# A change to a kernel

A Trainium2 kernel in raw Bass. Each change is traced through the code before it is run; then its result is given, and at the end why.

## The inputs

From the reference program:

~~~python
D_MODEL = 1024
BATCH = 1
SEQ = 512
DEPTH = 4
CHUNK = 64
N_MIXERS = 3
CONV_A_WIDTH = 31
CONV_C_WIDTH = 3
SGU_BLOCK = 128
SGU_HEADS = 8
SGU_WIDTH = 2 * D_MODEL
SGU_GROUP = SGU_WIDTH // SGU_HEADS
D_FF = -(-8 * D_MODEL // (3 * 256)) * 256
D_PLE = 256
ALPHA = (2 * DEPTH) ** 0.25
BETA = (8 * DEPTH) ** -0.25
LN_EPS = 1e-5
N_A = (DEPTH + 2) // 3
N_B = (DEPTH + 1) // 3
N_C = DEPTH // 3
kernel_name = "interleaved_conv_sgu_shortconv_deepnorm_trunk"
_drawn_inputs = setup_inputs
def setup_inputs(seed: int = 0) -> dict:
    key = jax.random.key(seed)
    ks = jax.random.split(key, 32)
    f32 = jnp.float32
    def nrm(k, shape, scale):
        return jax.random.normal(k, shape, f32) * scale
    D, E = D_MODEL, SGU_WIDTH
    return {
        "x": nrm(ks[0], (BATCH, SEQ, D), 1.0),
        "p": nrm(ks[1], (DEPTH, BATCH, SEQ, D_PLE), 1.0),
        "a_w_pw1": nrm(ks[2], (N_A, D, 2 * D), D ** -0.5),
        "a_b_pw1": nrm(ks[3], (N_A, 2 * D), 0.02),
        "a_w_dw": nrm(ks[4], (N_A, CONV_A_WIDTH, D), CONV_A_WIDTH ** -0.5),
        "a_b_dw": nrm(ks[5], (N_A, D), 0.02),
        "a_ln_g": 1.0 + nrm(ks[6], (N_A, D), 0.02),
        "a_ln_b": nrm(ks[7], (N_A, D), 0.02),
        "a_w_pw2": nrm(ks[8], (N_A, D, D), BETA * D ** -0.5),
        "b_w_in": nrm(ks[9], (N_B, D, 2 * E), D ** -0.5),
        "b_b_in": nrm(ks[10], (N_B, 2 * E), 0.02),
        "b_ln_g": 1.0 + nrm(ks[11], (N_B, E), 0.02),
        "b_ln_b": nrm(ks[12], (N_B, E), 0.02),
        "b_w_s": nrm(ks[13], (N_B, SGU_HEADS, SGU_BLOCK, SGU_BLOCK), SGU_BLOCK ** -0.5),
        "b_b_s": 1.0 + nrm(ks[14], (N_B, SGU_HEADS, SGU_BLOCK), 0.02),
        "b_w_out": nrm(ks[15], (N_B, E, D), BETA * E ** -0.5),
        "c_w_in": nrm(ks[16], (N_C, D, 3 * D), D ** -0.5),
        "c_w_conv": nrm(ks[17], (N_C, CONV_C_WIDTH, D), CONV_C_WIDTH ** -0.5),
        "c_w_out": nrm(ks[18], (N_C, D, D), BETA * D ** -0.5),
        "ln1_g": 1.0 + nrm(ks[19], (DEPTH, D), 0.02),
        "ln1_b": nrm(ks[20], (DEPTH, D), 0.02),
        "ln2_g": 1.0 + nrm(ks[21], (DEPTH, D), 0.02),
        "ln2_b": nrm(ks[22], (DEPTH, D), 0.02),
        "ffn_w_gate": nrm(ks[23], (DEPTH, D, D_FF), D ** -0.5),
        "ffn_w_up": nrm(ks[24], (DEPTH, D, D_FF), D ** -0.5),
        "ffn_w_down": nrm(ks[25], (DEPTH, D_FF, D), BETA * D_FF ** -0.5),
        "ple_w_gate": nrm(ks[26], (DEPTH, D, D), D ** -0.5),
        "ple_w_proj": nrm(ks[27], (DEPTH, D_PLE, D), D_PLE ** -0.5),
        "ple_norm_g": 1.0 + nrm(ks[28], (DEPTH, D), 0.02),
    }
def setup_inputs(seed=0):
    import zlib
    import numpy as np
    out = dict(_drawn_inputs(seed))
    spreads = {}
    factors = {'a_b_pw1': 8.0,
     'a_b_dw': 8.0,
     'a_ln_g': 54.896,
     'a_ln_b': 55.532,
     'b_b_in': 8.0,
     'b_ln_g': 64.0,
     'b_ln_b': 64.0,
     'b_b_s': 64.0,
     'ple_norm_g': 3.228,
     'ln1_g': 3.374,
     'ln1_b': 3.429,
     'ln2_g': 3.327,
     'ln2_b': 3.459}
    for name, (base, spread) in spreads.items():
        noise = np.random.default_rng([zlib.crc32(name.encode()), seed]).standard_normal(out[name].shape)
        drawn = base * np.exp(spread * noise) if base else spread * noise
        out[name] = __import__('jax').numpy.asarray(drawn.astype(out[name].dtype))
    for name, factor in factors.items():
        out[name] = (out[name] * factor).astype(out[name].dtype)
    return out
~~~

## The kernel

This version passes the check below. Parts that the changes do not touch are left out, as marked.

~~~python
from contextlib import ExitStack
import concourse.bass as bass
from concourse import mybir
ALU = mybir.AluOpType
ACT = mybir.ActivationFunctionType
F32 = mybir.dt.float32
F32R = mybir.dt.float32r
P = 128
BANK = 512
D_MODEL = 1024
SEQ = 512
DEPTH = 4
CHUNK = 64
X_PIECES = ((0, 1), (1, 1), (2, 2), (4, 2), (6, 2))
TAPS_A = 31
TAPS_C = 3
PHASES = 4
ROWS = P // PHASES
# ... lines 19 to 32 stand in the diff
D_FF = 2816
D_PLE = 256
ALPHA = (2 * DEPTH) ** 0.25
EPS = 1e-5
DT = D_MODEL // P
FT = D_FF // P
ET = SGU_WIDTH // P
TT = SEQ // P
PAD = TAPS_A - 1
UK = 2
RING = 6
TILES = 4
# ... lines 45 to 50 left out
PAIR_UNITS = 2
SPLIT_AT = 2 * PLAIN
WORK = 3
class Group:
    def __init__(self, stage, index, g, unit, units, mark):
        self.stage, self.index, self.g, self.unit, self.units, self.mark = stage, index, g, unit, units, mark
# ... lines 57 to 61 left out
    def end(self):
        return self.mark + self.units - 1 + TILES
class Stage:
    def __init__(self, kind, layer, k_tiles):
        self.kind, self.layer, self.k_tiles = kind, layer, k_tiles
        self.groups = []
        self.src0 = self.gate0 = self.prod0 = self.norm = self.apply = self.out0 = None
def plan():
    stages, freed = [], {}
    at = {"unit": 0, "g": 0, "mark": 0, "x": DT, "gate": 0, "prod": 0, "halves": 0, "apply": 0, "whole": 0, "pair": 0}
    def stage(kind, layer, k_tiles, n_groups, source=DT, skip=None, first=0):
# ... lines 73 to 75 left out
        s.gate0, s.prod0 = at["gate"], at["prod"]
# ... lines 77 to 114 left out
    def write(s, tiles=DT):
        s.out0 = at["x"]
        at["x"] += tiles
    for layer in range(DEPTH):
        width = DT
# ... lines 120 to 127 stand in the diff
            table_g = at["g"]
            freed[table_g] = ("rowsum_saved", 1)
# ... lines 130 to 134 left out
            for q, g in enumerate(s.mix_g):
                freed[g] = ("uf_ready", TILES * (q + 1))
# ... lines 137 to 161 left out
def trunk(nc, ins, out):
    stages, totals, freed = plan()
# ... lines 164 to 167 left out
    with ctx:
        base = [nc.sbuf_base]
# ... lines 170 to 173 left out
        def also(name, words, dt, at):
            return nc.alloc_sbuf_tensor_at(name, [P, words], dt, offset=at)
        raw, raw_at = sb("raw", RING * UK * BANK)
        w_lo = also("w_lo", RING * UK * BANK, F32R, raw_at)
        w_hi, hi_at = sb("w_hi", RING * UK * BANK, F32R)
        w_hi_f32 = also("w_hi_f32", RING * UK * BANK, F32, hi_at)
        xf, _ = sb("xf", DT * SEQ)
        a_hi, a_at = sb("a_hi", DT * SEQ, F32R)
# ... lines 182 to 188 stand in the diff
        tmp, tmp_at = sb("tmp", 6 * SEQ)
        sums_lo = also("sums_lo", 2 * SEQ, F32R, tmp_at + 4 * 4 * SEQ)
        mean, mean_at = sb("mean", SEQ)
        var, _ = sb("var", SEQ)
        mean_var = also("mean_var", 2 * SEQ, F32R, mean_at)
        pair_sums = also("pair_sums", 2 * SEQ, F32, mean_at)
        rstd, rstd_at = sb("rstd", SEQ)
        ysum = also("ysum", SEQ, F32R, rstd_at)
# ... lines 197 to 207 left out
        def tiles(t, m, n=1, width=SEQ):
            return t[:, m * width:(m + n) * width]
        def tile3(t, m, n, width=SEQ):
            return tiles(t, m, n, width).rearrange("p (n s) -> p n s", n=n)
        def many(ap, n):
            return ap.rearrange("p (o w) -> p o w", o=1).broadcast_to([P, n, ap.shape[1]])
        def bank(g, j, n=1):
            b = (g % 2) * TILES + j
            return psum[:, b * BANK:(b + n) * BANK]
# ... lines 217 to 225 left out
            return bank(g, 0, TILES).rearrange("p (h q n s) -> p h q n s", h=2, q=2, n=2)[:, :, q]
        def by_tiles(grp):
# ... lines 228 to 234 stand in the diff
        def by_halves(t, m):
            return tiles(t, m, 2).rearrange("p (n h s) -> p h n s", n=2, h=2)
        def gate_lo(m):
            return (h_hi, DT + m) if m < 6 else (h_lo, DT + m - 6)
        def norm_lo(s, m):
            return gate_lo(m) if s.kind == "ffn_out" else (a_lo, m)
        def normed_tile(s, m):
            return (h_f32, CONV_Y + m) if s.kind == "conv_in" else (xf, m)
# ... lines 243 to 245 left out
        def col(name, vec, m=0):
            c = ROW0[name] + vec * DT + m
            return prm[:, c:c + 1]
        HL = FT
        CONV_AT = 8 * SEQ
        CW = PAD + SEQ + 2
        conv_x = h_f32[:, CONV_AT:CONV_AT + DT * CW].rearrange("p (m s) -> p m s", m=DT)
        CONV_Y = HL + 8
        PROJ, PROJ_SQ = DT, 0
        V_BIAS, ROW_SUM, B_S, W_T, W_S = HL + 10, HL + 14, HL + 16, HL + 18, HL + 20
        def u_tile(f):
            return (8 + f, h_hi, 8 + f) if f < FT - 8 else (HL + 8 + f - (FT - 8), h_lo, 8 + f - (FT - 8))
        p_raw = tile3(a_f32, 2, 2).rearrange("p n s -> p (n s)")
        pt_hi, pt_lo = tiles(a_hi, 4, 2), tiles(a_hi, 6, 2)
# ... lines 260 to 294 stand in the diff
            h, n_v = SEGMENTS[i][1], SEQ // PHASES
            return (0, n_v) if h is None else (h * n_v // 2, n_v // 2)
        def segment_bank(s, i, r):
            return bank(s.taps_g + i % 2, r)[:, 0:segment_span(i)[1]]
        def moves(s, i, groups):
            n, (v0, n_v) = SEGMENTS[i][0], segment_span(i)
            y = by_phase(tiles(h_f32, CONV_Y + QUADS[n]))
            return [(rows(y, r)[:, PHASES - 1 - j, v0:v0 + n_v], rows(segment_bank(s, i, r), j))
                    for r in groups for j in range(PHASES)]
        HIGH, LOW = (2, 3), (0, 1)
        def moved(s, i):
# ... lines 306 to 319 stand in the diff
            hi, lo = (tiles(h_hi, at + 2 * c, 2) for at in (SUM_HI, SUM_LO))
            return hi, lo
        def sum_f32(c):
            return tiles(h_f32, SUM_LO + 2 * c, 2).rearrange("p (n s) -> p n s", n=TILES)
# ... lines 324 to 375 left out
        def hi_freed(u):
            for s in stages:
                if s.kind == "ffn_pairs" and 0 <= u - s.groups[-1].unit - PAIR_UNITS < RING:
                    end = s.groups[-1].unit + PAIR_UNITS
# ... lines 380 to 383 left out
        def sem(name):
            return ctx.enter_context(nc.semaphore(name))
# ... lines 386 to 388 left out
        pe_done = sem("pe_done")
# ... lines 390 to 392 left out
        prod_ready = sem("prod_ready")
# ... lines 394 to 399 left out
        pair_out = sem("pair_out")
# ... lines 401 to 409 left out
        z_ready = sem("z_ready")
        sq_ready = sem("sq_ready")
# ... lines 412 to 427 left out
        half_std = sem("half_std")
        half_norm = sem("half_norm")
# ... lines 430 to 447 stand in the diff
        rms_done = sem("rms_done")
# ... lines 449 to 464 left out
        rowsum_saved = sem("rowsum_saved")
        mix_done = sem("mix_done")
        uf_ready = sem("uf_ready")
# ... lines 468 to 473 left out
        const_ready = sem("const_ready")
# ... lines 475 to 482 left out
        dve_step = sem("dve_step")
# ... lines 484 to 490 stand in the diff
                self.eng, self.s, self.n = eng, s, 0
            def add(self, ins_):
                ins_.then_inc(self.s, 1)
                self.n += 1
# ... lines 495 to 521 left out
        def _(sp):
# ... lines 523 to 528 left out
            def parts_of(s, grp, k0):
                rows, whole = slice(k0, k0 + UK), slice(None)
# ... lines 531 to 553 left out
            def load_rows():
                n_dma = 0
                for name, n in ROW_LIST:
                    ap = ins[name]
                    ap = ap.rearrange("a b n -> (a b n)") if len(ap.shape) == 3 else ap.rearrange("a n -> (a n)")
                    rows = ap.rearrange("(r c) -> r c", c=P)
                    r, end = ROW0[name], ROW0[name] + n * DT
# ... lines 561 to 616 left out
        def _(pe):
# ... lines 618 to 634 left out
            def take_half(g):
                if g >= 2:
                    name, count = freed[g - 2]
# ... lines 638 to 645 left out
            def unit_by_k(s, grp, ku, waits, last=None, between=None):
                slot, by_token = (grp.unit + ku) % RING, s.kind == "sgu_v"
# ... lines 648 to 678 left out
            def unit_by_tile(s, grp, ku, waits):
                slot, by_token = (grp.unit + ku) % RING, s.kind == "sgu_v"
# ... lines 681 to 704 left out
            def centre(s):
                pe.wait_ge(moved_high, moved(s, CENTRE_IN - 1))
                pe.wait_ge(moved_low, moved(s, CENTRE_IN - 1))
                pe.wait_ge(ysum_ready, s.layer // 3 + 1)
                for h in range(2):
# ... lines 710 to 716 stand in the diff
                pe.wait_ge(conv_sums, 4 * (s.layer // 3) + 2 * h + 2)
                pe.matmul(hcol(half_bank(s, h, 1), h), ones[:, :], hcol(tiles(tmp, 4), h), start=True, stop=True)\
# ... lines 719 to 731 stand in the diff
                pe.wait_ge(pe_done, s.groups[-1].end())
                for i, (n, h) in enumerate(SEGMENTS):
                    if i < 2:
                        take_half(s.taps_g + i)
                    else:
                        pe.wait_ge(moved_high, moved(s, i - 2))
# ... lines 738 to 755 stand in the diff
                pe.wait_ge(y_ready, 2 * s.norm + h + 1)
# ... lines 757 to 788 left out
            def half_by_k(s, grp, ku, h, normed=None, between=None):
                slot = (grp.unit + ku) % RING
# ... lines 791 to 805 left out
            def half_by_tile(s, grp, ku, h, signal, normed=None):
                slot = (grp.unit + ku) % RING
# ... lines 808 to 936 left out
            def embed(s):
                name, count = freed[s.groups[0].g - 1]
# ... lines 939 to 1016 left out
        def _(act):
# ... lines 1018 to 1026 left out
            def split(u):
# ... lines 1028 to 1030 left out
                act.copy(hi_u[u % RING], raw_u[u % RING]).then_inc(hi_ready, 1)
            split_end = [0]
            def pair_hi(u):
# ... lines 1034 to 1037 left out
                act.copy(x_hi, raw_u[u % RING][:, HALF:4 * HALF]).then_inc(pair_x_hi, 1)
                act.wait_ge(pair_sums_ready, pair_count(u))
                act.copy(s_hi, sums).then_inc(hi_ready, 1)
                split_end[0] = u + 1
            def split_to(end):
                for u in range(split_end[0], min(end, totals["unit"])):
                    split(u)
                split_end[0] = max(end, split_end[0])
            act.copy(ones_r[:, :], ones[:, :]).then_inc(prm_ready, 1)
            act.wait_ge(first_landed, 32)
            act.copy(hi_u[0][:, 0:BANK], raw_u[0][:, 0:BANK]).then_inc(first_hi, 1)
            for m in range(DT):
                if m == 1:
                    act.wait_ge(raw_landed[0], 32)
                    act.copy(hi_u[0][:, BANK:2 * BANK], raw_u[0][:, BANK:2 * BANK]).then_inc(hi_ready, 1)
# ... lines 1053 to 1056 left out
                act.copy(tiles(h_hi, m), tiles(xf, m)).then_inc(x_hi_ready, 1)
            split_to(RING)
            act.wait_ge(prm_t_done, ROW_TILES)
            act.copy(prm[:, 0:N_ROWS], psum[:, TILES * BANK:TILES * BANK + N_ROWS]).then_inc(prm_ready, 1)
            act.wait_ge(prm_ready, 2)
            def load_silu():
                own.settle()
                own.add(act.activation(small[:, 121:122], ones[:, 0:1], ACT.Silu))
# ... lines 1065 to 1101 stand in the diff
                    .then_inc(centre_saved, 1)
            def conv_squares(s):
                z0 = Z_READY * (s.layer // 3)
                act.wait_ge(z_ready, z0 + 3)
                act.activation(tiles(tmp, 0, TILES), tiles(h_f32, CONV_Y, TILES), ACT.Square).then_inc(sq_ready, 1)
            def conv_square(s, m):
                act.wait_ge(z_ready, Z_READY * (s.layer // 3) + m)
                act.activation(square(m), tiles(h_f32, CONV_Y + m), ACT.Square).then_inc(sq_ready, 1)
            def conv_half_square(s, i):
                m, h = QUADS[SEGMENTS[i][0]], SEGMENTS[i][1]
                act.wait_ge(z_ready, Z_READY * (s.layer // 3) + i + 2)
                act.activation(hcol(square(m), h), hcol(tiles(h_f32, CONV_Y + m), h), ACT.Square).then_inc(sq_ready, 1)
            def embed(s, k):
                act.wait_ge(pt_done, 2 * s.layer + k + 1)
                act.copy(tiles(pt_hi, k), bank(s.groups[0].g + 1, k)).then_inc(pt_hi_ready, 1)
# ... lines 1117 to 1129 left out
            def half_moments(s, h):
# ... lines 1131 to 1133 left out
                act.copy(hcol(mean, h), at).then_inc(half_mean, 1)
# ... lines 1135 to 1156 left out
            def last_group(s):
# ... lines 1158 to 1172 left out
                half_root(s, 1)
                split_more()
# ... lines 1175 to 1193 stand in the diff
                half_root(s, 1)
                for q in range(TILES):
                    half_affine_pair(s, 1, q)
            def hi_of(ready, count, out, tile):
                act.wait_ge(ready, count)
                act.copy(out, tile).then_inc(x_hi_ready, 1)
# ... lines 1200 to 1205 left out
            def plain_hi(s, grp):
                act.wait_ge(prod_ready, s.prod0 + grp.index + 1)
                act.copy(tiles(h_hi, 2 * grp.index, 2), tiles(h_f32, HL + 2 * grp.index, 2)).then_inc(prod_hi, 1)
            def pairs_first(s, p):
                act.wait_ge(pe_done, s.groups[p].end())
                if PAIRS * s.layer + p >= 2:
                    act.wait_ge(pair_prod, PAIRS * s.layer + p - 1)
                act.copy(piece(pair_work(p), 1), piece(bank(s.groups[p].g, 0), 0)).then_inc(pair_first, 1)
            def pairs_gate(s, p):
                act.wait_ge(pair_out, PAIRS * s.layer + p + 1)
                gate = tiles(pair_work(p), 1)
                act.activation(gate, gate, ACT.Silu, scale=-1.0).then_inc(pair_gate, 1)
            def ffn_in(s):
# ... lines 1219 to 1221 left out
                for c in range(TILES):
                    act.wait_ge(token_sums, TILES * s.layer + c + 1)
                    act.copy(token_sum(c)[0], tiles(h_f32, SUM_LO + 2 * c, 2)).then_inc(token_hi, 1)
# ... lines 1225 to 1243 left out
            def hidden_split(s, ku):
                act.wait_ge(pe_done, s.groups[0].mark)
                act.wait_ge(pair_prod, PAIRS * s.layer + 2 * (ku - PLAIN) + 2)
                act.copy(tiles(h_hi, 2 * ku, 2), tiles(h_f32, HL + 2 * ku, 2)).then_inc(hidden_hi, 1)
            def epilogue(s, grp):
                g = grp.g
                if s.kind == "conv_in":
                    for i in range(2):
                        act.wait_ge(pe_done, grp.tile(2 + i))
# ... lines 1253 to 1267 stand in the diff
                        save_centre(s)
                        move(s, CENTRE_IN)
# ... lines 1270 to 1273 left out
                if s.kind == "short_in":
                    act.wait_ge(pe_done, grp.tile(1))
                    act.copy(tiles(tmp, 2 * (g % 2), 2), bank(g, 0, 2)).then_inc(gate_ready, 1)
                if s.kind == "short_gate":
                    act.wait_ge(prod_ready, s.prod0 + grp.index + 1)
                    for m in range(TILES * grp.index, TILES * (grp.index + 1)):
                        act.copy(tiles(a_hi, m), tiles(h_f32, CONV_Y + m)).then_inc(x_hi_ready, 1)
                if s.kind == "sgu_u":
                    for j in range(TILES):
                        f = TILES * grp.index + j
                        act.wait_ge(pe_done, grp.tile(j))
                        ins_ = act.activation(tiles(h_f32, u_tile(f)[0]), bank(g, j), ACT.Gelu_apprx_tanh,
                                              bias=col("b_b_in", f // DT, f % DT))
                        own.add(ins_) if j < TILES - 1 else ins_.then_inc(gelu_u, 1)
# ... lines 1288 to 1299 left out
                if s.kind == "ple_gate":
                    if grp.index == 1:
                        act.wait_ge(upd_ready, DT * s.layer + TILES)
                    if s is stages[-1] and grp.index == 1:
                        act.wait_ge(out_t_done, 1)
                        act.copy(out_sb(*OUT_PARTS[0]), out_psum(*OUT_PARTS[0])).then_inc(out_copied, 1)
# ... lines 1306 to 1365 left out
            for s in stages:
# ... lines 1367 to 1376 left out
                    ffn_in(s) if s.kind == "ffn_in" else ffn_pairs(s)
                    continue
# ... lines 1379 to 1389 stand in the diff
            act.copy(out_sb(*OUT_PARTS[1]), out_psum(*OUT_PARTS[1])).then_inc(out_copied, 1)
            act.wait_ge(out_t_done, 3)
            act.copy(out_sb(*OUT_PARTS[2])[:, 0:2], out_psum(*OUT_PARTS[2], 0, 2)).then_inc(out_last, 1)
        @block.vector
        def _(dve):
            own = Steps(dve, dve_step)
            def lo_of(ready, count, out_lo, x, out_hi):
                dve.wait_ge(ready, count)
                dve.tensor_tensor(out_lo, x, out_hi.bitcast(F32), ALU.subtract).then_inc(x_ready, 1)
# ... lines 1399 to 1436 left out
            def pair_outputs(s, p):
                grp, work = s.groups[p], pair_work(p)
                halves = bank(grp.g, 0, TILES)
                def up_first():
                    dve.wait_ge(pe_done, grp.end())
# ... lines 1442 to 1449 left out
                def gate():
                    dve.tensor_tensor(blocks2(piece(work, 2, 2)), many(piece(work, 3), 2), blocks2(piece(halves, 4, 2)), ALU.add)\
                       .then_inc(pair_out, 1)
                return up_first, up_second, up_last, gate
            def pair_product(s, p):
# ... lines 1455 to 1457 left out
                dve.tensor_tensor(tiles(h_f32, HL + SPLIT_AT + p), tiles(work, 0), tiles(work, 1), ALU.mult).then_inc(pair_prod, 1)
            def first_weight_lo(a, ready, done):
                dve.wait_ge(ready, 1)
                part = slice(a * BANK, (a + 1) * BANK)
                dve.tensor_tensor(lo_u[0][:, part], raw_u[0][:, part], hi_u[0][:, part].bitcast(F32), ALU.subtract)\
                   .then_inc(done, 1)
            for m in range(0, DT, UK):
# ... lines 1465 to 1471 left out
                for i in range(m, m + UK):
# ... lines 1473 to 1475 left out
                    lo_of(x_hi_ready, i + 1, tiles(h_lo, i), tiles(xf, i), tiles(h_hi, i))
            lo_to(RING)
# ... lines 1478 to 1488 stand in the diff
            def conv_bias(s, m):
# ... lines 1490 to 1498 stand in the diff
                for m in range(2):
                    own.add(dve.scalar_tensor_tensor(tiles(tmp, 4 + m), conv_tile(2 + m), conv_bias(s, 2 + m), conv_tile(m),
# ... lines 1501 to 1516 stand in the diff
                dve.scalar_tensor_tensor(y, y, conv_bias(s, m), part(mean[:, :]), ALU.add, ALU.subtract).then_inc(z_ready, 1)
            def conv_sums_of(s):
# ... lines 1519 to 1524 stand in the diff
                place_centred(s, 2)
                place_centred(s, 3)
                wait_moved(s, 2)
                place_centred(s, 4)
                dve.wait_ge(z_ready, z0 + 3)
# ... lines 1530 to 1536 stand in the diff
                own.add(dve.tensor_tensor(sum_z, sum_z, conv_tile(4), ALU.add))
                own.settle(back=1)
                own.add(dve.tensor_tensor(sum_sq, tiles(tmp, 0), tiles(tmp, 1), ALU.add))
# ... lines 1540 to 1558 stand in the diff
                dve.wait_ge(z_ready, Z_READY * c + i + 2)
                own.settle()
                ins_ = dve.tensor_tensor(hcol(tiles(tmp, 5), h), hcol(tiles(tmp, 5), h), hcol(conv_tile(m), h), ALU.add)
                ins_.then_inc(conv_sums, 1) if last else own.add(ins_)
# ... lines 1563 to 1569 stand in the diff
            def conv_norm(s):
# ... lines 1571 to 1593 left out
                for q in range(1, TILES):
# ... lines 1595 to 1604 stand in the diff
                        dve.wait_ge(enter_done, TILES * (s.layer // 3) + 2 * q + 2)
# ... lines 1606 to 1608 left out
                    own.add(dve.scalar_tensor_tensor(z, z, ALPHA, pair_bank(grp.g, q, h), ALU.mult, ALU.add))
# ... lines 1610 to 1625 left out
            def half_centre(s, h):
                dve.wait_ge(centre_kept, 2 * s.norm + h + 1)
                z = tile3h(xf, 0, 4, h)
                dve.tensor_tensor(z, z, many(hcol(mean, h), 4), ALU.subtract).then_inc(z_centred, 1)
# ... lines 1630 to 1651 left out
            def half_sums_of(s, h):
# ... lines 1653 to 1655 left out
                for j in range(TILES if h == 0 else 0):
                    dve.wait_ge(z_pair, 4 * n + 2 * h + j // 2 + 1)
                    own.settle()
                    ins_ = dve.tensor_tensor(t5, t5, hcol(tiles(xf, TILES + j), h), ALU.add)
# ... lines 1660 to 1831 left out
            def gated_input(s, grp):
                gate = tiles(tmp, 2 * (grp.g % 2), 2)
                dve.wait_ge(gate_ready, s.gate0 + grp.index + 1)
                for i in range(2):
                    m = 2 * grp.index + i
                    ins_ = dve.scalar_tensor_tensor(conv_x[:, m, PAD:PAD + SEQ], bank(grp.g, i),
# ... lines 1838 to 1841 left out
            def sum_tokens(s, c):
                x = lambda part, h: tile3h(xf, TILES * part, TILES, h)
                out = sum_f32(c)
                if c == 0:
                    ins_ = dve.tensor_tensor(out, x(0, 0), x(0, 1), ALU.subtract)
                elif c == 1:
                    ins_ = dve.tensor_tensor(out, x(1, 1), x(0, 1), ALU.subtract)
                else:
                    dve.wait_ge(token_sums, TILES * s.layer + c)
                    ins_ = dve.scalar_tensor_tensor(out, sum_f32(c - 1), -1.0, x(c - 2, 0), ALU.mult, ALU.subtract)
# ... lines 1852 to 1904 left out
            def epilogue(s, grp):
# ... lines 1906 to 1910 left out
                if s.kind == "short_in":
                    m0 = 2 * grp.index
                    dve.wait_ge(gate_ready, s.gate0 + grp.index + 1)
                    dve.wait_ge(pe_done, grp.end())
                    dve.tensor_tensor(conv_x[:, m0:m0 + 2, PAD:PAD + SEQ], banks3(g, 2, 2),
                                      three(tiles(tmp, 2 * (g % 2), 2), 2), ALU.mult).then_inc(prod_ready, 1)
                    dve.wait_ge(prod_ready, s.prod0 + grp.index + 1)
                    own.settle()
                    convolve(s, m0, "c_w_conv", 0, 0, TAPS_C, TAPS_C, None)
# ... lines 1920 to 1931 stand in the diff
                        gated_input(s, s.groups[2])
# ... lines 1933 to 1952 stand in the diff
                        conv_sums_of(s)
                        conv_norm(s)
                if s.kind == "short_gate":
                    own.settle()
                    y4 = tiles(h_f32, CONV_Y + TILES * grp.index, 4)
                    dve.wait_ge(pe_done, grp.end())
                    dve.tensor_tensor(y4, y4, bank(g, 0, 4), ALU.mult).then_inc(prod_ready, 1)
                    for m in range(TILES * grp.index, TILES * (grp.index + 1)):
                        lo_of(x_hi_ready, s.out0 + m + 1, tiles(a_lo, m), tiles(h_f32, CONV_Y + m), tiles(a_hi, m))
                if s.kind == "sgu_v":
                    q = grp.index
                    vq = v[:, :, q * BANK:(q + 1) * BANK]
                    if q == 0:
                        dve.wait_ge(sgu_landed, 48)
                        dve.wait_ge(rowsum_done, 1)
                        dve.tensor_scalar(tiles(h_f32, ROW_SUM, 2), bank(s.table_g, 2, 2), float(D_MODEL), None,
                                          ALU.mult).then_inc(rowsum_saved, 1)
                        dve.wait_ge(rowsum_saved, 1)
                    dve.wait_ge(pe_done, grp.end())
# ... lines 1972 to 2087 left out
~~~

## The check

Each version is built for the chip and then run in the instruction-level simulator with its race detector on. The run must end, and the outputs must be finite and agree with the reference within bounds. A version can fail by a data race, a semaphore race, a deadlock, NaN or inf, wrong values, a read of memory that it has not written, or a refusal by the build. The simulator fills memory that was never written with NaN and refuses most reads of bytes that still belong to an earlier tile.

## Change 1, to the kernel above

~~~diff
--- before.py
+++ after.py
@@ -19,14 +19,15 @@
 STEPS = TAPS_A + PHASES - 1
 BLOCKS = TAPS_A + 2 * (PHASES - 1)
 QUADS = (2, 3, 4, 5, 6, 7)
-ACT_BLOCKS = 2
-A_BLOCKS = 3
+A_BLOCKS = 4
 SEGMENTS = ((0, None), (1, None), (2, None), (3, None), (4, 0), (5, 0), (4, 1), (5, 1))
 WHOLE = 4
+VECTOR_MOVES = 2
 CENTRE_IN, CENTRE_AT = 3, 20
-STATS_AT = 18
-Z_READY = 9
-DIAGS_A_UNIT = 6
+STATS_AT = 22
+LAST = len(SEGMENTS) - 1
+Z_READY = 3 + len(SEGMENTS) - 2
+SQ_READY = len(SEGMENTS) - 1
 SGU_BLOCK = 128
 SGU_HEADS = 8
 SGU_WIDTH = 2 * D_MODEL
@@ -120,8 +121,8 @@
         if layer % 3 == 0:
             s = stage("conv_in", layer, DT, 4)
             s.taps_g = at["g"]
-            freed[s.taps_g] = ("z_ready", Z_READY * (layer // 3) + Z_READY - 1)
-            freed[s.taps_g + 1] = ("z_ready", Z_READY * (layer // 3) + Z_READY)
+            for i in (LAST - 1, LAST):
+                freed[s.taps_g + i % 2] = ("moved_low", len(SEGMENTS) * (layer // 3) + i + 1)
             at["g"] += 2
             apply(s)
         elif layer % 3 == 1:
@@ -182,7 +183,6 @@
         a_lo, _ = sb("a_lo", DT * SEQ, F32R)
         rep, _ = sb("rep", ROWS)
         a_f32 = also("a_f32", 2 * DT * SEQ, F32, a_at)
-        a_blocks = also("a_blocks", 2 * DT * SEQ, F32R, a_at)
         h_hi, h_at = sb("h_hi", FT * SEQ, F32R)
         h_lo, _ = sb("h_lo", FT * SEQ, F32R)
         h_f32 = also("h_f32", 2 * FT * SEQ, F32, h_at)
@@ -228,7 +228,7 @@
             return grp.stage.kind in ("ffn_in", "ple_gate") and grp.index == 1
         def half_bank(s, h, i):
             if s.kind == "conv_in":
-                return bank(s.taps_g + h, 2 + i)
+                return bank(s.taps_g + (LAST + 1 + h) % 2, 2 + i)
             return bank(s.groups[-1].tail_g + 1, 2 * h + i)
         def centre_bank(s, h):
             return bank(s.groups[-1].g + 1, 2 * h if s.kind == "mixer_out" and s.layer % 3 == 0 else h)
@@ -260,35 +260,14 @@
         x_in = a_f32[:, 0:TT * D_MODEL]
         v = a_f32[:, 0:TT * SGU_WIDTH].rearrange("p (t e) -> p t e", t=TT)
         SPLIT_LOW = CONV_AT + DT * CW
-        SPLIT_HIGH = (CONV_Y + DT) * SEQ
-        N_LOW = (HL * SEQ - SPLIT_LOW) // CW
-        N_SPLIT = 2 * len(QUADS) - 3
         BLOCK_WORDS = BLOCKS * ROWS
-        H_BLOCKS = (len(QUADS) - A_BLOCKS) * BLOCK_WORDS
-        TAPS_AT = SPLIT_HIGH + (N_SPLIT - N_LOW) * CW - HL * SEQ
-        assert TAPS_AT + 2 * TAPS_A * DT <= HL * SEQ and CW <= 2 * SEQ and CW % PHASES == 0
-        assert 2 * A_BLOCKS * BLOCK_WORDS <= 2 * DT * SEQ and H_BLOCKS + CW <= CONV_AT
-        def conv_split(n, part):
-            slot = 2 * n + part - 1
-            if slot < 0:
-                return mean_var[:, 0:CW]
-            if slot < N_LOW:
-                at = SPLIT_LOW + slot * CW
-                return h_hi[:, at:at + CW]
-            if slot < N_SPLIT:
-                at = SPLIT_HIGH - HL * SEQ + (slot - N_LOW) * CW
-                return h_lo[:, at:at + CW]
-            return (h_hi, h_lo)[part][:, H_BLOCKS:H_BLOCKS + CW]
+        assert CW % PHASES == 0 and A_BLOCKS * BLOCK_WORDS <= 2 * DT * SEQ
+        assert SPLIT_LOW + (len(QUADS) - A_BLOCKS) * BLOCK_WORDS <= HL * SEQ
         def by_phase(ap):
             return ap.rearrange("p (v q) -> p q v", q=PHASES)
-        def phased(ap):
-            return ap.rearrange("p (q v) -> p q v", q=PHASES)
-        def tap_blocks(n, part):
-            t, i = (a_blocks, 2 * n + part) if n < A_BLOCKS else ((h_hi, h_lo)[part], n - A_BLOCKS)
-            return t[:, i * BLOCK_WORDS:(i + 1) * BLOCK_WORDS]
-        def tap_block(n, k, part, count=1):
-            at = (PHASES - 1 + k) * ROWS
-            return tap_blocks(n, part)[:, at:at + count * ROWS]
+        def tap_blocks(n):
+            t, at = (a_f32, n * BLOCK_WORDS) if n < A_BLOCKS else (h_f32, SPLIT_LOW + (n - A_BLOCKS) * BLOCK_WORDS)
+            return t[:, at:at + BLOCK_WORDS]
         def rows(ap, r):
             return ap[r * ROWS:(r + 1) * ROWS]
         def segment_span(i):
@@ -306,14 +285,11 @@
             return len(SEGMENTS) * (s.layer // 3) + i + 1
         def mean_bank(s):
             return bank(s.taps_g, 0, 2).rearrange("p (h s) -> p h s", h=2)[:, :, SEQ // PHASES:SEQ // PHASES + HALF]
-        SQUARES = DT + TILES
         def square(m):
-            return tiles(a_f32, SQUARES + m - TILES)
+            return tiles(h_f32, m - TILES)
         def prm_taps(s):
             c = ROW0["a_w_dw"] + s.layer // 3 * TAPS_A * DT
             return prm[:, c:c + TAPS_A * DT]
-        taps_hi = h_lo[:, TAPS_AT:TAPS_AT + TAPS_A * DT]
-        taps_lo = h_f32[:, HL * SEQ + TAPS_AT + TAPS_A * DT:HL * SEQ + TAPS_AT + 2 * TAPS_A * DT]
         SUM_HI, SUM_LO = SPLIT_AT + 2, SPLIT_AT + 2 + 2 * TILES
         assert SUM_LO + 2 * TILES <= FT
         def token_sum(c):
@@ -430,18 +406,12 @@
         half_hi = sem("half_hi")
         half_affine = sem("half_affine")
         half_lo = sem("half_lo")
-        blocks_ready = sem("blocks_ready")
         blocks_made = sem("blocks_made")
-        taps_hi_ready = sem("taps_hi_ready")
-        taps_lo_ready = sem("taps_lo_ready")
-        conv_hi_ready = sem("conv_hi_ready")
-        conv_lo_ready = sem("conv_lo_ready")
         conv_sums = sem("conv_sums")
         enter_done = sem("enter_done")
         taps_done = sem("taps_done")
         moved_high = sem("moved_high")
         moved_low = sem("moved_low")
-        no_blocks = sem("no_blocks")
         proj_sq = sem("proj_sq")
         proj_freed = sem("proj_freed")
         rms_sums = sem("rms_sums")
@@ -484,7 +454,7 @@
         act_step = sem("act_step")
         by_name = {"prod_ready": prod_ready, "gate_ready": gate_ready, "proj_freed": proj_freed, "gelu_u": gelu_u,
                    "vsum_ready": vsum_ready, "y_ready": y_ready, "z_pair": z_pair, "z_whole": z_whole, "z_ready": z_ready,
-                   "rowsum_saved": rowsum_saved, "uf_ready": uf_ready, "pair_out": pair_out}
+                   "moved_low": moved_low, "rowsum_saved": rowsum_saved, "uf_ready": uf_ready, "pair_out": pair_out}
         block = ctx.enter_context(nc.Block())
         class Steps:
             def __init__(self, eng, s):
@@ -710,7 +680,7 @@
                     last = pe.matmul(mean_bank(s)[:, h], ones_r[:, :], hcol(ysum, h), start=True, stop=True)
                 last.then_inc(centre_done, 1)
             def conv_stats(s, h):
-                pe.wait_ge(moved_high, moved(s, len(SEGMENTS) - 2 + h))
+                pe.wait_ge(moved_high, moved(s, LAST - 1 + h))
                 pe.wait_ge(conv_sums, 4 * (s.layer // 3) + 2 * h + 1)
                 pe.matmul(hcol(half_bank(s, h, 0), h), ones[:, :], hcol(tiles(tmp, 5), h), start=True, stop=True)\
                     .then_inc(half_stats, 1)
@@ -719,13 +689,10 @@
                     .then_inc(half_stats, 1)
             def quad_tap(s, i, e):
                 n, (v0, n_v) = SEGMENTS[i][0], segment_span(i)
-                at = e % PHASES * (CW // PHASES) + e // PHASES + v0
-                for w, x in ((0, 1), (1, 0), (0, 0)):
-                    for r in range(PHASES):
-                        moving = rows(conv_split(n, x), r)[:, at:at + n_v]
-                        block = rows(tap_blocks(n, w), r)[:, e * ROWS:e * ROWS + P]
-                        last = pe.matmul(segment_bank(s, i, r), block, moving, start=(e == 0 and (w, x) == (0, 1)),
-                                         stop=(e == STEPS - 1 and (w, x) == (0, 0)))
+                for r in range(PHASES):
+                    moving = rows(by_phase(conv_x[:, QUADS[n], :]), r)[:, e % PHASES, e // PHASES + v0:e // PHASES + v0 + n_v]
+                    block = rows(tap_blocks(n), r)[:, e * ROWS:e * ROWS + P]
+                    last = pe.matmul(segment_bank(s, i, r), block, moving, start=(e == 0), stop=(e == STEPS - 1))
                 return last
             def conv_taps(s):
                 c = s.layer // 3
@@ -738,18 +705,13 @@
                         pe.wait_ge(moved_low, moved(s, i - 2))
                     if i == CENTRE_IN + 1:
                         pe.wait_ge(centre_saved, c + 1)
-                    pe.wait_ge(conv_lo_ready, len(QUADS) * c + n + 1)
-                    if n < ACT_BLOCKS:
-                        pe.wait_ge(blocks_ready, ACT_BLOCKS * c + n + 1)
-                    else:
-                        pe.wait_ge(blocks_made, (len(QUADS) - ACT_BLOCKS) * c + n - ACT_BLOCKS + 1)
-                    if n >= A_BLOCKS:
-                        pe.wait_ge(no_blocks, c + 1)
+                    pe.wait_ge(prod_ready, s.prod0 + QUADS[n] // 2 + 1)
+                    pe.wait_ge(blocks_made, len(QUADS) * c + n + 1)
                     for e in range(STEPS):
                         last = quad_tap(s, i, e)
                         if i == CENTRE_IN and e == CENTRE_AT:
                             centre(s)
-                        if i == len(SEGMENTS) - 1 and e == STATS_AT:
+                        if i == LAST and e == STATS_AT:
                             conv_stats(s, 0)
                     last.then_inc(taps_done, 1)
             def centre_half(s, h):
@@ -1065,37 +1027,15 @@
             def load_sqrt():
                 own.settle()
                 own.add(act.activation(small[:, 120:121], ones[:, 0:1], ACT.Sqrt))
-            def no_block(t, at, count):
-                return act.activation(t[:, at * ROWS:(at + count) * ROWS].rearrange("p (n s) -> p n s", n=count),
-                                      many(rep[:, :], count), ACT.Copy, scale=0.0)
-            def no_blocks_of(t, n):
-                edge = PHASES - 1
-                no_block(t, 0, edge)
-                for i in range(1, n):
-                    no_block(t, i * BLOCKS - edge, 2 * edge)
-                return no_block(t, n * BLOCKS - edge, edge)
-            def block_tap(s, n, k):
-                c, m = s.layer // 3, QUADS[n]
-                act.activation(tap_block(n, k, 0), rep[:, :], ACT.Copy, scale=col("a_w_dw", c * TAPS_A + k, m))
-                ins_ = act.activation(tap_block(n, k, 1), rep[:, :], ACT.Copy, scale=taps_lo[:, k * DT + m:k * DT + m + 1])
-                if k + 1 == TAPS_A:
-                    ins_.then_inc(blocks_ready, 1)
-            def split_with_blocks(s, u):
-                split_to(u + 1)
-                i = u - s.groups[2].unit
-                if i == 0:
-                    act.wait_ge(taps_lo_ready, s.layer // 3 + 1)
-                    act.wait_ge(const_ready, 4 + PHASES)
-                    no_blocks_of(a_blocks, 2 * A_BLOCKS)
-                for j in range(DIAGS_A_UNIT * i, min(DIAGS_A_UNIT * (i + 1), ACT_BLOCKS * TAPS_A)):
-                    block_tap(s, j // TAPS_A, j % TAPS_A)
-            def conv_hi(s, n):
-                act.copy(phased(conv_split(n, 0)), by_phase(conv_x[:, QUADS[n], :])).then_inc(conv_hi_ready, 1)
             def move(s, i):
                 act.wait_ge(taps_done, moved(s, i))
                 for y, out_of in moves(s, i, HIGH):
                     last = act.copy(y, out_of)
                 last.then_inc(moved_high, 1)
+                if i < VECTOR_MOVES:
+                    for y, out_of in moves(s, i, LOW):
+                        last = act.copy(y, out_of)
+                    last.then_inc(moved_low, 1)
             def save_centre(s):
                 act.wait_ge(centre_done, s.layer // 3 + 1)
                 act.activation(mean[:, :].rearrange("p (h s) -> p h s", h=2), mean_bank(s), ACT.Copy, scale=2.0)\
@@ -1175,19 +1115,19 @@
                 for q in range(TILES):
                     half_affine_pair(s, 1, q)
             def conv_norm(s):
-                for i in (4, 5):
+                for i in range(WHOLE, LAST):
                     move(s, i)
-                    conv_half_square(s, i)
-                move(s, 6)
+                    if i < LAST - 1 or WHOLE == LAST - 1:
+                        conv_half_square(s, i)
                 load_sqrt()
                 half_moments(s, 0)
                 half_root(s, 0)
-                move(s, 7)
+                move(s, LAST)
                 load_silu()
-                conv_half_square(s, 6)
+                conv_half_square(s, LAST - 1)
                 half_affine_pair(s, 0, 0)
                 half_affine_pair(s, 0, 1)
-                conv_half_square(s, 7)
+                conv_half_square(s, LAST)
                 half_affine_pair(s, 0, 2)
                 half_affine_pair(s, 0, 3)
                 half_moments(s, 1)
@@ -1253,15 +1193,8 @@
                         ins_ = act.activation(tiles(tmp, 2 * (g % 2) + i), bank(g, 2 + i), ACT.Sigmoid,
                                               bias=col("a_b_pw1", 2 * (s.layer // 3) + 1, 2 * grp.index + i))
                         own.add(ins_) if i == 0 else ins_.then_inc(gate_ready, 1)
-                    if grp.index == 0:
-                        act.copy(taps_hi, prm_taps(s)).then_inc(taps_hi_ready, 1)
                     if grp.index == 3:
                         act.wait_ge(pe_done, s.groups[-1].end())
-                        no_blocks_of(h_hi, len(QUADS) - A_BLOCKS)
-                        no_blocks_of(h_lo, len(QUADS) - A_BLOCKS).then_inc(no_blocks, 1)
-                        act.wait_ge(prod_ready, s.prod0 + 4)
-                        conv_hi(s, 4)
-                        conv_hi(s, 5)
                         split_more(AHEAD)
                         for i in range(CENTRE_IN):
                             move(s, i)
@@ -1379,11 +1312,7 @@
                 for grp in s.groups:
                     if s.kind == "conv_in" and grp.index > 0:
                         for u in range(split_end[0], grp.unit + grp.units + LEAD):
-                            split_with_blocks(s, u)
-                            if u == s.groups[3].unit + s.groups[3].units + 1:
-                                act.wait_ge(prod_ready, s.prod0 + 3)
-                                for n in range(WHOLE):
-                                    conv_hi(s, n)
+                            split_to(u + 1)
                     split_to(grp.unit + grp.units + LEAD)
                     epilogue(s, grp)
             act.wait_ge(out_t_done, 2)
@@ -1478,11 +1407,6 @@
             dve.wait_ge(prm_ready, 2)
             def three(ap, n):
                 return ap.rearrange("p (n s) -> p n s", n=n)
-            def move_low(s, i):
-                dve.wait_ge(taps_done, moved(s, i))
-                for y, out_of in moves(s, i, LOW):
-                    last = dve.tensor_copy(y, out_of)
-                last.then_inc(moved_low, 1)
             def wait_moved(s, i):
                 dve.wait_ge(moved_high, moved(s, i))
                 dve.wait_ge(moved_low, moved(s, i))
@@ -1490,9 +1414,12 @@
                 return col("a_b_dw", s.layer // 3, m)
             def conv_tile(m, n=1):
                 return tiles(h_f32, CONV_Y + m, n)
+            def move_low(s, i):
+                dve.wait_ge(taps_done, moved(s, i))
+                for y, out_of in moves(s, i, LOW):
+                    last = dve.tensor_copy(y, out_of)
+                last.then_inc(moved_low, 1)
             def centre_sum(s):
-                move_low(s, 0)
-                move_low(s, 1)
                 own.settle()
                 wait_moved(s, 0)
                 wait_moved(s, 1)
@@ -1501,16 +1428,13 @@
                                                      ALU.add, ALU.add))
                 own.settle()
                 dve.tensor_tensor(ysum[:, :], tiles(tmp, 4), tiles(tmp, 5), ALU.add).then_inc(ysum_ready, 1)
-                move_low(s, 2)
             def make_blocks(s, n):
-                if n >= A_BLOCKS:
-                    dve.wait_ge(pe_done, s.groups[-1].end())
-                m = QUADS[n]
-                for part in range(2):
-                    taps = (taps_lo if part else prm_taps(s)).rearrange("p (k m) -> p k m", m=DT)[:, :, m:m + 1]
-                    last = dve.tensor_tensor(three(tap_block(n, 0, part, TAPS_A), TAPS_A), many(rep[:, :], TAPS_A),
-                                             taps.broadcast_to([P, TAPS_A, ROWS]), ALU.mult)
-                last.then_inc(blocks_made, 1)
+                blocks, edge = tap_blocks(n).rearrange("p (k s) -> p k s", k=BLOCKS), PHASES - 1
+                taps = prm_taps(s).rearrange("p (k m) -> p k m", m=DT)[:, :, QUADS[n]:QUADS[n] + 1]
+                own.add(dve.memset(blocks[:, 0:edge], 0.0))
+                own.add(dve.memset(blocks[:, BLOCKS - edge:BLOCKS], 0.0))
+                dve.tensor_tensor(blocks[:, edge:edge + TAPS_A], many(rep[:, :], TAPS_A),
+                                  taps.broadcast_to([P, TAPS_A, ROWS]), ALU.mult).then_inc(blocks_made, 1)
             def place_centred(s, m, h=None):
                 part = (lambda ap: ap) if h is None else (lambda ap: hcol(ap, h))
                 y = part(conv_tile(m))
@@ -1519,6 +1443,7 @@
                 c = s.layer // 3
                 z0 = Z_READY * c
                 sum_sq, sum_z, both = tiles(tmp, 4), tiles(tmp, 5), tiles(tmp, 4, 2)
+                move_low(s, 2)
                 dve.wait_ge(centre_saved, c + 1)
                 dve.tensor_tensor(three(conv_tile(0, 2), 2), three(conv_tile(0, 2), 2), many(mean[:, :], 2), ALU.subtract)\
                    .then_inc(z_ready, 1)
@@ -1530,7 +1455,7 @@
                 own.add(dve.tensor_tensor(both, conv_tile(0, 2), conv_tile(2, 2), ALU.add))
                 own.settle()
                 own.add(dve.tensor_tensor(sum_z, sum_sq, sum_z, ALU.add))
-                dve.wait_ge(sq_ready, 7 * c + 1)
+                dve.wait_ge(sq_ready, SQ_READY * c + 1)
                 own.add(dve.tensor_tensor(tiles(tmp, 0, 2), tiles(tmp, 0, 2), tiles(tmp, 2, 2), ALU.add))
                 dve.wait_ge(z_ready, z0 + 4)
                 own.settle(back=1)
@@ -1540,19 +1465,18 @@
                 move_low(s, 3)
                 wait_moved(s, 3)
                 place_centred(s, 5)
-                dve.wait_ge(sq_ready, 7 * c + 2)
+                dve.wait_ge(sq_ready, SQ_READY * c + 2)
                 own.settle()
                 own.add(dve.tensor_tensor(sum_sq, sum_sq, square(4), ALU.add))
                 dve.wait_ge(z_ready, z0 + 5)
                 own.add(dve.tensor_tensor(sum_z, sum_z, conv_tile(5), ALU.add))
-                dve.wait_ge(sq_ready, 7 * c + 3)
+                dve.wait_ge(sq_ready, SQ_READY * c + 3)
                 own.settle(back=1)
                 own.add(dve.tensor_tensor(sum_sq, sum_sq, square(5), ALU.add))
             def move_half(s, i):
-                m, h = QUADS[SEGMENTS[i][0]], SEGMENTS[i][1]
                 move_low(s, i)
                 wait_moved(s, i)
-                place_centred(s, m, h)
+                place_centred(s, QUADS[SEGMENTS[i][0]], SEGMENTS[i][1])
             def add_half(s, i):
                 c, m, h = s.layer // 3, QUADS[SEGMENTS[i][0]], SEGMENTS[i][1]
                 last = i % 2 == 1
@@ -1563,7 +1487,7 @@
             def add_half_square(s, i):
                 c, m, h = s.layer // 3, QUADS[SEGMENTS[i][0]], SEGMENTS[i][1]
                 last = i % 2 == 1
-                dve.wait_ge(sq_ready, 7 * c + i)
+                dve.wait_ge(sq_ready, SQ_READY * c + i)
                 own.settle()
                 ins_ = dve.tensor_tensor(hcol(tiles(tmp, 4), h), hcol(tiles(tmp, 4), h), hcol(square(m), h), ALU.add)
                 ins_.then_inc(conv_sums, 1) if last else own.add(ins_)
@@ -1595,10 +1519,6 @@
                     half_scale(s, 1, q)
                     half_lo_pair(s, 1, q - 1)
                 half_lo_pair(s, 1, 3)
-            def conv_lo(s, n):
-                dve.wait_ge(conv_hi_ready, len(QUADS) * (s.layer // 3) + n + 1)
-                dve.tensor_tensor(phased(conv_split(n, 1)), by_phase(conv_x[:, QUADS[n], :]),
-                                  phased(conv_split(n, 0).bitcast(F32)), ALU.subtract).then_inc(conv_lo_ready, 1)
             def enter_half(s, grp, h):
                 for q in range(2):
                     if h == 0:
@@ -1920,12 +1840,12 @@
                 if s.kind == "conv_in":
                     w = ("a_w_dw", s.layer // 3 * TAPS_A)
                     if grp.index == 0:
-                        dve.wait_ge(taps_hi_ready, s.layer // 3 + 1)
-                        dve.tensor_tensor(taps_lo, prm_taps(s), taps_hi.bitcast(F32), ALU.subtract).then_inc(taps_lo_ready, 1)
                         gated_input(s, s.groups[0])
                         own.settle()
                         ahead = s.groups[3].unit + s.groups[3].units + LEAD
                         convolve(s, 0, *w, 0, 10, TAPS_A, "a_b_dw", lo_end_at=ahead)
+                        make_blocks(s, 0)
+                        make_blocks(s, 1)
                         gated_input(s, s.groups[1])
                         convolve(s, 0, *w, 10, 21, TAPS_A, "a_b_dw", fresh=False, lo_end_at=ahead)
                     if grp.index == 2:
@@ -1933,20 +1853,14 @@
                         ahead = s.groups[3].unit + s.groups[3].units + LEAD
                         lo_more()
                         convolve(s, 0, *w, 21, 24, TAPS_A, "a_b_dw", fresh=False, lo_end_at=ahead)
-                        conv_lo(s, 0)
-                        conv_lo(s, 1)
+                        make_blocks(s, 2)
                         lo_more()
                         convolve(s, 0, *w, 24, TAPS_A, TAPS_A, "a_b_dw", fresh=False, lo_end_at=ahead)
-                        conv_lo(s, 2)
-                        make_blocks(s, 2)
+                        make_blocks(s, 3)
                         gated_input(s, s.groups[3])
-                        conv_lo(s, 3)
-                        make_blocks(s, 3)
-                        conv_lo(s, 4)
-                        conv_lo(s, 5)
                         make_blocks(s, 4)
+                        make_blocks(s, 5)
                         lo_to(ahead)
-                        make_blocks(s, 5)
                         lo_more(AHEAD)
                         centre_sum(s)
                     if grp.index == 3:
~~~

### Trace

1. The diff, in order.
   - Constants: `A_BLOCKS` 3→4, new `VECTOR_MOVES` and `LAST`, `STATS_AT` 22, derived `Z_READY` and `SQ_READY`.
   - `plan`: the taps groups are freed by `moved_low` instead of `z_ready`.
   - Buffers: `a_blocks`, `conv_split`, `taps_hi` and `taps_lo` go; `tap_blocks` becomes fp32 in `a_f32` and `h_f32`; `square` moves to `h_f32`.
   - Semaphores: `blocks_ready`, `no_blocks`, `conv_hi_ready`, `conv_lo_ready` and the taps pair go.
   - PE: `quad_tap` makes one fp32 pass and `conv_taps` waits on `prod_ready` and `blocks_made`.
   - ScalarE: block making and `conv_hi` go; `move` also does the low rows for segments 0 and 1; the `conv_norm` loops are rewritten.
   - VectorE: all six blocks are made here; `move_low(s, 2)` moves; `conv_lo` goes.

2. Constants. `SEGMENTS` has 8 entries, so `LAST` = 7, `Z_READY` = 3+8-2 = 9 and `SQ_READY` = 7. These equal the old 9 and literal 7. `half_bank` takes (7+1+h)%2 = h, as before. ScalarE's `range(WHOLE, LAST)` is 4, 5, 6, with half squares at 4 and 5 only, so the old order stands.

3. Space. `BLOCK_WORDS` = 37*32 = 1184. Four blocks take 4736 of the 8192 words of `a_f32`. `CW` = 544, `SPLIT_LOW` = 4096+4352 = 8448, and two blocks end at 10816, under 11264. Blocks 4 and 5 therefore lie past `conv_x` (4096 to 8447), past x hi (0 to 4095), and below `h_lo`.

4. Reads of `conv_x` by PE. The view is 136 positions by 4 phases. At e = 0 it reads columns 0, 4, ..., 508. At e = 20 it starts at column 20. At e = 33 the phase is 1, v runs 8 to 135, and the last column is 541, the last data column (30+512-1). The two trailing columns are never touched. Each `r` uses 32 partitions and its own bank, so different row tiles do not share a bank, which the Trainium skill's PSUM page demands. Both operands are fp32, with 128 output columns. `start=(e == 0)` opens each bank once and `stop` falls on e = 33.

5. Does PE read `conv_x` before it is written? Tiles 2 and 3 need `prod0 + 2`, tiles 4 and 5 need 3, tiles 6 and 7 need 4. VectorE calls `gated_input` for groups 0, 1, 2, 3 in that order, and each covers tiles 2*index and the next. `pe.wait_ge(prod_ready, s.prod0 + QUADS[n] // 2 + 1)` is the matching count.

6. Blocks. `make_blocks` zeroes taps 0..2 and 34..36 and fills 3..33, so all 37 are written. The memsets increment `dve_step`; the product increments `blocks_made`. VectorE is strict FIFO, and the three instructions write disjoint words. PE's six waits are `6*c + n + 1`, and the calls run n = 0, 1 (index 0), 2, 3, 4, 5 (index 2): six per conv layer.

7. Do the early blocks overwrite live `a_f32`? Blocks 0 and 1 follow `gated_input(s, s.groups[0])`, which waits `gate_ready`, itself after PE finished group tiles. MATMULs complete in program order, so PE's earlier reads of `x_in` in layer 0, or `pt_hi`/`pt_lo` before layer 3, are finished. Later writes of `a_hi` by the normalisation come after segments 4 and up, while blocks 0 to 3 are last read in segment 3. No overlap in time remains.

8. `rep`. The removed ScalarE block carried `act.wait_ge(const_ready, 4 + PHASES)`. Formerly VectorE's first read of `rep` also followed `conv_hi_ready`, hence that wait. Who now orders `rep` before `make_blocks(s, 0)`? No printed VectorE line waits on `const_ready`. VectorE does wait `prm_ready` 2, which follows PE's parameter transposes, and their own waits on constants are left out. So are several VectorE opening lines and the engine that writes `rep`. The printed text neither shows the wait nor excludes it. This stays an open risk of a data race.

9. Removed taps split: `taps_lo_ready` guarded only `taps_lo`, now gone; `prm_taps` is covered by VectorE's `dve.wait_ge(prm_ready, 2)`. `no_blocks` guarded the H zero blocks, now made by VectorE under `blocks_made`. The old `pe_done` wait protected `h_hi` from word 0; the new place misses x hi, so it is not needed.

10. `moved_low` has two incrementers. ScalarE gives counts 1 and 2; VectorE gives 3 to 8. VectorE's `centre_sum` does `wait_moved(s, 0)` and `wait_moved(s, 1)` before `move_low(s, 2)`, so its increments come after both of ScalarE's. Layer 3 continues at 9 and 10, after layer 0's eight. A wait for 3 can be met one way only.

11. Does `move_low(s, 2)` come too late? PE's `centre` at segment 3, e = 20 waits `moved(s, 2)` and `ysum_ready`. VectorE sends `ysum_ready`, ends index 2, then in `conv_sums_of` does `move_low(s, 2)` before `dve.wait_ge(centre_saved, c + 1)`. PE can proceed to `centre_done`, ScalarE saves, and VectorE wakes. ScalarE moves 0, 1, 2 before its later saves. No cycle forms.

12. The freed condition is weaker: `moved_low` 7 and 8 say nothing of ScalarE's reads of banks r = 2, 3. For segment 6, `conv_stats(s, 0)` makes PE wait `moved_high` for 6. For segment 7, mixer_out needs normalised half 0 from `half_affine_pair(s, 0, 0)`, which ScalarE issues after `move(s, LAST)`, and ScalarE is strict FIFO. `by_name` has gained `moved_low`, so the lookup resolves. Neither half's statistics reads were covered by the old `z_ready` condition of its own group either: half 0's are a data dependency of the same matmuls, and half 1's placement in PE order lies in left-out lines the diff leaves alone.

13. `square(4..7)` now lands on `h_f32` tiles 0 to 3, old x hi. ScalarE waits `act.wait_ge(pe_done, s.groups[-1].end())` at index 3 before any square, so PE has read those tiles. VectorE reads each square after its `sq_ready` count 7c+2, 7c+3, 7c+i. The words are fp32 and written first.

14. Weight progress: `split_to(u + 1)` keeps the same range, and `lo_to(ahead)` now follows `make_blocks(s, 5)`, which has no wait, so no weight unit hangs on it.

15. Weighing: arithmetic loses no precision, since fp32 replaces a three-product split. Counts, spans, buffer lifetimes and `moved_low` all close. The riskiest new access is VectorE's early read of `rep`, whose ordering rests on unprinted lines and is not shown to be missing; the riskiest changed access, PE over segment 7's high banks, is closed by `move(s, LAST)` before `half_affine_pair(s, 0, 0)`. The forecast is a pass, with a data race on `rep` as the alternative.

Verdict before the run: it passes the check (chance of passing: 66 in 100).

### Result

The version failed with a data race.

~~~text
RaceCondition: Single-core race (core 0)
READ(rep_56) without proper synchronization with prior op WRITE(rep_56) which is Pool instruction #13, but this READ is only synchronized with Pool instructions through #8.
Prior Instruction I-1430 :  PL TensorScalarAffineSelect out=[dt.float32@rep_56_set:[[32, 128], [1, 32]]] in=[R[Pool_val_1065353216_1431], dt.float32@rep_56_set:[[32, 128], [1, 32]]] base=-96 pattern=[[-1, 32]] channel_multiplier=1 compare_op=AluOpType.not_equal fill_value=nan  update:S[const_ready]++1
Current Instruction I-23629 : DVE TensorTensor out=[dt.float32@a_f32_57_set+96:[[8192, 128], [1, 992]]] in=[dt.float32@rep_56_set:[[32, 128], [0, 31], [1, 32]], dt.float32@prm_69_set+306:[[896, 128], [8, 31], [0, 32]]] op=AluOpType.mult  update:S[blocks_made]++1
~~~

## Trying a fix

Step 8 names this fault: `make_blocks(s, 0)`, writing `a_f32` from word 96, reads `rep` ordered only through Pool #8, while Pool #13 writes it with a `const_ready` increment. VectorE needs the deleted ScalarE wait, `4 + PHASES` = 8, inside `make_blocks`, the shared place covering every such read.

~~~diff
--- before.py
+++ after.py
@@ -1432,4 +1432,5 @@
                 blocks, edge = tap_blocks(n).rearrange("p (k s) -> p k s", k=BLOCKS), PHASES - 1
                 taps = prm_taps(s).rearrange("p (k m) -> p k m", m=DT)[:, :, QUADS[n]:QUADS[n] + 1]
+                dve.wait_ge(const_ready, 4 + PHASES)
                 own.add(dve.memset(blocks[:, 0:edge], 0.0))
                 own.add(dve.memset(blocks[:, BLOCKS - edge:BLOCKS], 0.0))
~~~

The wait orders each `rep` read after the counted Pool writes, using the count that the old ScalarE reader used. It takes no space and adds no increment; later calls find the count already met. A deadlock would need Pool's constants to depend on VectorE's convolution, which is unlikely. The main remaining risk is a second fault hidden behind the first, in `moved_low` or in the new places of the squares and blocks. A pass is favoured. Chance of passing: 85 in 100.

The patched version passed the check.

The run confirms that `dve.wait_ge(const_ready, 4 + PHASES)` cures the race in the simulator (the patched version was not run on a chip), and no second fault showed. The edge memsets do not read `rep`, yet they wait as well. The wait could stand just before the product, or once before `make_blocks(s, 0)`. No part of the change is undone, and the forecast's other risks did not appear. That eight increments of `const_ready` cover the last write of `rep` rests on Pool lines that are left out here; the passing run bears it out.

## Why change 1 failed

The Trainium skill's architecture overview gives the rule: engines run in parallel and synchronise only through semaphores, so unsynchronised access to the same memory is a real hazard.

Before the change, VectorE reached its first block product only after `conv_lo(s, 0)`. That waited on `conv_hi_ready`, which ScalarE raised after its own wait on the constants.

Whether VectorE would in fact overtake Pool on a chip is a matter of timing, not run.

The trace in hindsight. Step 8 asked the right question, "Who now orders `rep` before `make_blocks(s, 0)`?", then left it open, and step 15 forecast a pass with the race as the alternative. It weighed `prm_ready` 2 as a possible cover through PE's unseen waits.

The printed code argued against that. ScalarE itself ran `act.wait_ge(prm_ready, 2)` and still took `act.wait_ge(const_ready, 4 + PHASES)` before its first read of `rep`. That later wait is strong evidence that `prm_ready` does not cover `rep`. `4 + PHASES` also points to increments tied to the phases, likely the `rep` selects, since `base=-96` in the message is minus three times `ROWS` = 32. With that wait deleted and no printed VectorE wait replacing it, a data race was the better forecast.

Step 4's "128 output columns" holds for the whole segments only; `segment_span` gives the halves 64. Step 6 counts six waits of PE on `blocks_made`; the loop over `SEGMENTS` makes eight, with six distinct counts.

To carry over. When a change deletes a wait on one engine and moves its work to another, list each buffer that wait covered, directly or for an engine that waited on the old engine's later semaphores, and find what now orders each reader: its own wait or a chain through another engine. A wait that the old engine took after an earlier semaphore is evidence that the earlier one does not cover the buffer.
